# A change to a kernel

A Trainium2 kernel in raw Bass. Each change is traced through the code before it is run; then its result is given, and at the end why.

## The inputs

From the reference program:

~~~python
D_MODEL = 1024
BATCH = 1
SEQ = 256
DEPTH = 2
A_HEADS = 4
A_KEY_DIM = 128
A_VAL_DIM = 128
A_KEY_WIDTH = A_HEADS * A_KEY_DIM
A_WIDTH = A_HEADS * A_VAL_DIM
HGRN_CHUNK = 64
B_WIDTH = D_MODEL - A_WIDTH
B_BLOCKS = 8
B_BLOCK_DIM = B_WIDTH // B_BLOCKS
B_CONV = 4
RG_C = 8.0
C_HEADS = 16
C_HEAD_DIM = D_MODEL // C_HEADS
Q_BLOCK = 128
D_FF = 2816
FFN_CONV = 3
EPS = 1e-6
N_EVEN = (DEPTH + 1) // 2
N_ODD = DEPTH // 2
EVEN_SIZES = (A_KEY_WIDTH, A_KEY_WIDTH, A_WIDTH, A_WIDTH, B_WIDTH, B_WIDTH)
EVEN_IN = sum(EVEN_SIZES)
ODD_SIZES = (D_MODEL, D_MODEL, D_MODEL, C_HEADS)
ODD_IN = sum(ODD_SIZES)
N_MIXERS = 2
N_EVEN_2 = (DEPTH + 1) // 2
N_ODD_2 = DEPTH // 2
MLA_HEADS = 16
QK_NOPE = 64
QK_ROPE = 32
V_DIM = 64
Q_LORA = 384
KV_LORA = 256
MLA_IN = Q_LORA + KV_LORA + QK_ROPE
ROPE_THETA = 10000.0
NEG_INF = -1e30
S5_GROUP = 16
S5_GROUPS = D_MODEL // S5_GROUP
S5_STATE = 64
DT_MIN = 0.001
DT_MAX = 0.1
N_EXPERTS = 8
TOP_K = 2
D_FF_EXPERT = 3584
def setup_inputs(seed=0):
    out = dict(first_inputs(seed))
    for name, value in second_inputs(seed + 1).items():
        if name != "x":
            out[name + "_2"] = value
    return out
def setup_inputs(seed=0):
    import zlib
    import numpy as np
    out = dict(_drawn_inputs(seed))
    spreads = {}
    factors = {'hgrn_lb_logits': 4.924,
     'rg_ba': 8.0,
     'rg_bx': 8.0,
     'ffn_conv_b': 3.364,
     'mix_norm_2': 2.893,
     'mla_q_norm_2': 8.0,
     'mla_kv_norm_2': 5.224,
     's5_lambda_re_2': 64.0,
     's5_lambda_im_2': 26.824,
     's5_log_dt_2': 39.2,
     's5_b_re_2': 59.384,
     's5_b_im_2': 50.248,
     's5_c_re_2': 29.936,
     's5_c_im_2': 51.24,
     'ffn_norm_2': 3.825}
    for name, (base, spread) in spreads.items():
        noise = np.random.default_rng([zlib.crc32(name.encode()), seed]).standard_normal(out[name].shape)
        drawn = base * np.exp(spread * noise) if base else spread * noise
        out[name] = __import__('jax').numpy.asarray(drawn.astype(out[name].dtype))
    for name, factor in factors.items():
        out[name] = (out[name] * factor).astype(out[name].dtype)
    return out
~~~

## The kernel

This version passes the check below. Parts that the changes do not touch are left out, as marked.

~~~python
from contextlib import ExitStack
import numpy as np
import concourse.bass as bass
from concourse import mybir
P = 128
T = 256
D = 1024
KD = D // P
HEADS = 16
HD = D // HEADS
ROPE = 32
EPS = 1e-6
# ... lines 13 to 20 left out
EXPERTS = 8
# ... lines 22 to 31 left out
RING = 7
TURNS = FE_TILES // RING
ROUNDS = EXPERTS * TURNS
WEIGHTED_AT = 16
RETURN_AT = 16
ZEROED = 16 * (EXPERTS + 3)
CAP = 88
# ... lines 39 to 45 left out
TURN_B = float(np.float32(np.floor((2 * np.pi - TURN_A) * 2.0**21) / 2.0**21))
TURN_C = float(np.float32(2 * np.pi - TURN_A - TURN_B))
INV_TURN = float(np.float32(1 / (2 * np.pi)))
# ... lines 49 to 80 left out
FFN = {"ffn0": FF_TILES, "ffn1": FF_TILES, "ffn2": FF_TILES, "moe": EXPERTS * FE_TILES}
# ... lines 82 to 131 left out
def build_program(nc, a):
    ctx = ExitStack()
    with ctx:
# ... lines 135 to 152 left out
        wr = sb("wr", [P, KD, EXPERTS])
# ... lines 154 to 157 left out
        tiny = sb("tiny", [P, 24, 8])
        idx = sb("idx", [P, 2, 8], mybir.dt.uint32)
        col = sb("col", [P, 32])
        crowded = sb("crowded", [P, 1], mybir.dt.int32)
        pos_i = sb("pos_i", [1, T], mybir.dt.int32)
        rows_in = nc.dram_tensor("rows_in", (EXPERTS * T, D), F32, kind="Internal").ap()
        rows_out = nc.dram_tensor("rows_out", ((EXPERTS + 2) * CAP, D), F32, kind="Internal").ap()
# ... lines 165 to 169 left out
        before = cst[:, CST["before"]:CST["before"] + P]
# ... lines 171 to 195 left out
        def y_sum(d):
            return ps[:, d // 5, d % 5 * CAP:d % 5 * CAP + CAP]
        def pair(f, k):
            return ps[:, 4 + f % 2 * 2 + k, 0:T]
        def gate_up(f, k):
            if f % RING == RING - 1:
                return ps[:, 6, k * CAP:(k + 1) * CAP]
            return ps[:, 4 + f % RING % 2, k * CAP:(k + 1) * CAP]
# ... lines 204 to 250 left out
        moe_loaded = [sem(f"moe_loaded{i}") for i in range(RING)]
        moe_free = sem("moe_free")
        mo = {n: sem("mo_" + n) for n in (
            "sel", "pos", "posm", "flag", "hturned", "htaken", "pick", "gathered", "xready", "place",
# ... lines 255 to 312 left out
        xg = part(12, 3)[:, 0:KD * CAP].rearrange("p (a n) -> p a n", a=KD)
        first_picks = [part(i)[:, 0:2 * CAP].rearrange("p (g n) -> p g n", g=2) for i in (22, 23)]
        ye = part(18, 4)[0:CAP]
        weighted = part(17)[:, 0:2 * CAP].rearrange("p (g n) -> p g n", g=2)
        place = part(23)[0:CAP]
        ysum = part(26, 3)[:, 0:KD * CAP].rearrange("p (a n) -> p a n", a=KD)
# ... lines 319 to 322 left out
        k0T = part(37).rearrange("p (q n) -> p q n", q=KD)
        abar = mixT[:].rearrange("p a n -> p (a n)").rearrange("p (r t c) -> p r t c", r=2, t=S5_TILES)
        aT = proj[:, 8:16].rearrange("p a n -> p (a n)").rearrange("p (r q n) -> p r q n", r=2, q=KD)
        caT = part(12, 8).rearrange("p (r q n) -> p r q n", r=2, q=KD)
        xin = yT[:].rearrange("p a n -> p (a n)").rearrange("p (g d) -> p g d", g=2)
        spare = [part(20, 4), part(28, 4)]
        bexp = mixT[:].rearrange("p a n -> p (a n)").rearrange("p (r t c) -> p r t c", r=2, t=S5_TILES)
        bbar = proj[:, 8:16].rearrange("p a n -> p (a n)").rearrange("p (r t c) -> p r t c", r=2,
                                                                   t=S5_TILES)
        bT = vtok[:].rearrange("p r (q n) -> p r q n", n=P)
        cT = yT[:].rearrange("p a n -> p (a n)").rearrange("p (r q n) -> p r q n", r=2, q=KD)
        DT, LA, ANG, TRN, RED, MAG, SIN, ABS, COS, AR, AI, DEN, GR, GI, PHI, S1, AFULL, MAG2, PHI2 = range(19)
        (LMAX, LD0, LD1, LD2, LSUM, LREC, LB, OML, SPA, SPE, SPL, SPM, SP4, SP8, LG0, LG1, MX0, MX1,
         IX0, IX1, CB0, CB1, GA, GB) = range(24)
        scale_of = {"fox": 1.0, "mla": float(np.float32((HD + ROPE) ** -0.5))}
        at0 = {"fox": 0, "mla": HEADS}
        mix_at = {"fox": KD, "mla": 2 * KD}
        mix0 = {"even_out": 0, "odd_out": KD, "mla_o": 2 * KD}
        tile_slots = [(len(LOADED) - SLOTS + h // 2) % SLOTS for h in range(RING)]
        places = [slots[s][:, h % 2 * (UP + DOWN):(h % 2 + 1) * (UP + DOWN)]
                  for h, s in enumerate(tile_slots)]
        ups, downs = [x[:, 0:UP] for x in places], [x[:, UP:UP + DOWN] for x in places]
        hrow = proj[:, 8:16].rearrange("p a n -> p (a n)").rearrange("p (g d) -> p g d", g=2)
        xl = proj[0:CAP, 16:20].rearrange("p a n -> p (a n)")
        returned = [yT[:, 4:8].rearrange("p a n -> p (a n)"),
                    xbp[:].rearrange("p a n -> p (a n)")[:, 0:D],
                    rgw[:].rearrange("p k j n -> p (k j n)"), part(34, 4)]
        where = part(25)[:, 16:64].rearrange("p (n c) -> p n c", c=8)
        slot_row, back_row = idx[:, 0, 0:4], idx[:, 0, 4:8]
        no_rows = mixT[0:CAP, 0:4].rearrange("p a n -> p (a n)")
        block = ctx.enter_context(nc.Block())
        @block.sync
        def _(sp):
            for g in range(2):
                sp.dma_start(xin[:, g], a["x"][g]).then_inc(x_loaded[g], 16)
            sp.dma_start(cst[:, :], a["cst"]).then_inc(small_loaded, 16)
            sp.dma_start(vec[:, :], a["vec"]).then_inc(small_loaded, 16)
            first = UNIT_TILES // 2 * KD * P
            sp.wait_ge(slot_free, 1)
            sp.dma_start(slots[0][:, 0:first], a["w_even_in"][0, :, 0:first]).then_inc(first_loaded, 16)
            sp.dma_start(slots[0][:, first:], a["w_even_in"][0, :, first:]).then_inc(slot_loaded[0], 16)
            for name in STREAM:
                sizes, u0, w = phase_units(name), UNIT0[name], a["w_" + name]
                def load(u, unit, name=name, sizes=sizes, w=w, u0=u0):
                    sp.wait_ge(slot_free, unit + u0 + 1)
                    sp.dma_start(slots[(u0 + u) % SLOTS][:, 0:sizes[u]],
                                 w[bass.ds(unit, 1), :, 0:sizes[u]].rearrange("o p n -> p (o n)")
                                 ).then_inc(slot_loaded[(u0 + u) % SLOTS], 16)
                fours = len(sizes) // SLOTS if name in FFN and name != "ffn2" else 0
                if fours:
                    with sp.Fori(0, fours) as i:
                        for u in range(SLOTS):
                            load(u, i * SLOTS + u)
                for u in range(fours * SLOTS, len(sizes)):
                    if name == "even_in" and u == 0:
                        continue
                    load(u, u)
                    if name == "ffn2" and u == SLOTS - 1:
                        sp.wait_ge(x_ready, 6 * KD)
                        sp.dma_start(cT, a["s5_cT"]).then_inc(s5_loaded, 16)
                        sp.dma_start(bexp, a["s5_b"]).then_inc(s5_loaded, 16)
                    if name == "even_in" and u == 1:
                        for dst, small in ((rgw[:, :, :, :], "rgw"), (wf[:, :, :], "wf"),
                                           (wr[:, :, :], "wr"), (pos_i[:, :], "positions")):
                            sp.dma_start(dst, a[small]).then_inc(late_loaded, 16)
            def left(s):
                return SLOTS + max(n for n in range(len(LOADED)) if n % SLOTS == s) + 1
            def load_tile(h, unit):
                sp.dma_start(places[h], a["w_moe"][bass.ds(unit, 1), :, :].rearrange(
                                 "o p n -> p (o n)")).then_inc(moe_loaded[h], 16)
            for h in range(RING):
                sp.wait_ge(slot_free, left(tile_slots[h]))
                load_tile(h, h)
            with sp.Fori(1, ROUNDS) as i:
                for h in range(RING):
                    sp.wait_ge(moe_free, i * RING + h + 1)
                    load_tile(h, i * RING + h)
            sp.wait_ge(moe_free, ROUNDS * RING + 1)
            sp.dma_start(places[0][0:1, 0:P], a["w_moe"][0, 0:1, 0:P]).then_inc(moe_loaded[0], 16)
            for g in range(2):
# ... lines 403 to 408 stand in the diff
            pool.memset(ones[:, :], 1.0).then_inc(cleared, 1)
            pool.memset(xbp[:, :, 0:3], 0.0).then_inc(cleared, 1)
            pool.memset(no_rows, 0.0).then_inc(cleared, 1)
            pool.wait_ge(late_loaded, 16 * 4)
            pool.wait_ge(cleared, 3)
            for e in range(EXPERTS):
                pool.dma_start(rows_in[e * T:e * T + CAP, :], no_rows).then_inc(mo["scattered"], 16)
            for e in range(EXPERTS - 1, EXPERTS + 2):
                pool.dma_start(rows_out[e * CAP:(e + 1) * CAP, :], no_rows
                               ).then_inc(mo["scattered"], 16)
            pool.wait_ge(hg["scopied"], 2)
            pool.affine_select(out=sc, in_=sc, pattern=[[0, 16], [1, CHUNK]], base=0,
                               channel_multiplier=-1, compare_op=ALU.is_ge, fill=0.0
                               ).then_inc(hg["masked"], 1)
            pool.wait_ge(mix_ready, KD)
            for b in (0, 2):
                pool.tensor_copy(mask3[:, b * P:(b + 1) * P], mask).then_inc(at["maskmade"], 1)
            pool.memset(mask3[:, P:2 * P], 0.0).then_inc(at["maskmade"], 1)
            def load(e):
                if e > 2:
                    pool.wait_ge(mo["loaded"], 16 * (e - 2))
                n = CAP if e < EXPERTS else 1
                at_ = min(e, EXPERTS - 1) * T
                pool.dma_start(xl[0:n], rows_in[at_:at_ + n, :]).then_inc(mo["loaded"], 16)
            pool.wait_ge(mo["scattered"], ZEROED)
            pool.wait_ge(mo["rows"], 3)
            for n in range(4):
                pool.indirect_dma_start(
                    out=rows_in, out_offset=bass.IndirectOffsetOnAxis(ap=slot_row[:, n:n + 1], axis=0),
                    in_=hrow[:, n // 2], in_offset=None).then_inc(mo["scattered"], 16)
            pool.wait_ge(mo["scattered"], ZEROED + 16 * 4)
            load(2)
            for e in range(EXPERTS - 1):
                if e + 3 <= EXPERTS + 1:
                    pool.wait_ge(mo["gathered"], 2 * (e + 3))
                    load(e + 3)
                pool.wait_ge(mo["yeready"], 2 * e + 2)
                pool.dma_start(rows_out[e * CAP:(e + 1) * CAP, :], ye).then_inc(mo["ystored"], 16)
            pool.wait_ge(mo["ystored"], 16 * (EXPERTS - 1))
            for n in range(4):
                pool.indirect_dma_start(
                    out=returned[n], out_offset=None, in_=rows_out,
                    in_offset=bass.IndirectOffsetOnAxis(ap=back_row[:, n:n + 1], axis=0)
                    ).then_inc(mo["returned"], 16)
            pool.wait_ge(mo["returned"], 16 * 4)
        @block.scalar
        def _(act):
            own = Order(act, act_own)
            def squares(name, src, ready, first, at_=0):
                for c in range(dict(NORMS)[name]):
                    act.wait_ge(ready, first + c + 1)
                    act.activation(sq[:, at_ + c], src[:, c], ACT.Square).then_inc(sq_ready, 1)
            def root(name):
                n = NORM_NO[name]
                act.wait_ge(sum_ready, n + 1)
                if n:
                    act.wait_ge(rstd_ready, n)
                act.activation(rms[:, :], sum_of(name), ACT.Sqrt, bias=EPS,
                               scale=1.0 / (P * dict(NORMS)[name])).then_inc(rms_ready, 1)
            def pre_norm(name):
                squares(name, xT, x_ready, (X_VERSION[name] - 1) * KD)
                root(name)
            def late_norm(name, gain, i0, table=None):
                for c in range(KD):
                    act.wait_ge(x_ready, (X_VERSION[name] - 1) * KD + c + 1)
                    act.activation(hT[:, c], xT[:, c], ACT.Copy, scale=v(gain, i0 + c)
                                   ).then_inc(h_ready, 1)
                    act.activation(sq[:, c], xT[:, c], ACT.Square).then_inc(sq_ready, 1)
                root(name)
                if table:
                    act.activation(stat[:, 0, 0:1], ones[:, 0:1], table)
            def take(phase, i, dst, func=ACT.Copy, **kw):
                n = TILE0[phase] + i
                act.wait_ge(tile_ready, n + 1)
                src = (ps[:, 2 + n % 2, 0:T] if phase == "s5_in" else
                       glu_tile(i) if phase == "s5_glu" else
                       even_tile(i) if phase == "even_in" else work(n))
                act.activation(dst, src, func, **kw).then_inc(tile_taken, 1)
            def post_linear_norm(phase, name):
                for i in range(KD + 1):
# ... lines 489 to 685 left out
            def s5_parameters(k):
# ... lines 687 to 694 left out
                act.activation(s5p[:, COS], s5p[:, ABS], ACT.Sin, scale=-1.0,
                               bias=float(np.pi / 2)).then_inc(s5["trig"], 1)
            def mla():
# ... lines 698 to 705 left out
                act.activation(cos, mag_, ACT.Sin, scale=-1.0, bias=float(np.pi / 2)
# ... lines 707 to 722 left out
            def s5_mixer():
# ... lines 724 to 731 left out
                def sincos(q):
# ... lines 733 to 737 left out
                    act.activation(scs[q % 2], scs[q % 2], ACT.Sin, scale=-TWO_PI_SAFE,
                                   bias=float(np.pi / 2)).then_inc(s5["sincos"], 1)
# ... lines 740 to 792 left out
            def experts_gathered():
                with act.Fori(0, ROUNDS) as i:
                    for j in range(RING):
                        n = i * RING + (FT0["moe"] + j)
                        act.wait_ge(up_ready, 2 * n + 2)
                        act.activation(gbuf[j % 4][:, 0:CAP], gate_up(j, 0), ACT.Silu
                                       ).then_inc(gate_act, 1)
            def experts():
                act.wait_ge(mo["flag"], 1)
                with act.If(act.value_load(crowded[0:1, 0:1], min_val=0, max_val=1) == 1):
# ... lines 803 to 813 left out
                with act.Else():
                    experts_gathered()
                    act.activation(stat[:, 0, 0:1], ones[:, 0:1], ACT.Sqrt)
                    act.wait_ge(moe_free, RING + EXPERTS * FE_TILES)
                    act.activation(ysum[:, 5:8], ps[:, 1, 0:3 * CAP].rearrange("p (a n) -> p a n", a=3),
                                   ACT.Copy).then_inc(mo["yetaken"], 1)
                    act.wait_ge(mo["yturned"], 2 * EXPERTS)
                    act.wait_ge(mo["ystored"], 16 * (EXPERTS - 1))
                    act.activation(ye[:, 512:1024], ps[0:CAP, 7, :], ACT.Copy
# ... lines 823 to 887 left out
        def _(pe):
# ... lines 889 to 922 left out
            def linear(phase, src, ready, first, some=None, ring=WORK, bank0=4):
                tiles, k = LINEAR[phase]
                per = UNIT_TILES if k == KD else tiles
                for i in some or range(tiles):
# ... lines 927 to 938 left out
                    if i % per == per - 1 or i == tiles - 1:
                        pe.wait_ge(tile_ready, n + 1)
                        pe.sem_inc(slot_free, 1)
# ... lines 942 to 952 left out
            def feed_forward(phase):
# ... lines 954 to 1002 left out
                pe.sem_inc(slot_free, 1)
            def dense_seven(phase):
# ... lines 1005 to 1073 left out
                pe.sem_inc(slot_free, 1)
            def hgrn_rglru():
                tiles = LINEAR["even_in"][0]
                def project(i):
# ... lines 1078 to 1091 left out
                    if i % UNIT_TILES == UNIT_TILES - 1 or i == tiles - 1:
                        pe.wait_ge(tile_ready, i + 1)
                        pe.sem_inc(slot_free, 1)
# ... lines 1095 to 1241 left out
            def values(phase, src, k, n0):
                units = len(phase_units(phase))
                for half in range(2):
# ... lines 1245 to 1253 left out
                    if units == 2 or half == 1:
                        pe.wait_ge(at["vtile"], n0 + 2 * half + 2)
                        pe.sem_inc(slot_free, 1)
# ... lines 1257 to 1317 left out
            def s5_mixer():
# ... lines 1319 to 1352 left out
                def glu(i, chunks):
# ... lines 1354 to 1365 left out
                    if chunks[-1] == KD - 1:
                        m.then_inc(tile_ready, 1)
                        if i % UNIT_TILES == UNIT_TILES - 1 or i == 2 * KD - 1:
                            pe.wait_ge(tile_ready, n + 1)
                            pe.sem_inc(slot_free, 1)
                pe.wait_ge(s5["bbar"], 2)
                for n in range(16):
                    r, q = divmod(n, 8)
                    m = pe.transpose(ps[:, 4 + n // 4, (n % 4) * P:(n % 4 + 1) * P],
                                     bbar[:, r, 4 * q:4 * q + 4, :].rearrange("p t c -> p (t c)"),
                                     ident)
                    if n % 4 == 3:
                        m.then_inc(s5["bturned"], 1)
                pe.wait_ge(s5_loaded, 32)
                for r in range(2):
                    for q in range(KD):
                        for j in range(4):
                            k = 32 * j
                            m = pe.matmul(ps[k:k + 32, 1, r * T + q * 32:r * T + q * 32 + 32],
                                          bbar[:, r, 4 * q + j, :], cT[:, r, q, k:k + 32],
                                          start=r == q == 0, stop=True, skip_group_check=True)
                m.then_inc(s5["kernel"], 1)
                pe.wait_ge(s5["astep"], 2)
                for n in range(16):
                    r, q = divmod(n, 8)
                    if n % 4 == 0:
                        pe.wait_ge(s5["btaken"], n // 4 + 1)
                    m = pe.transpose(ps[:, 4 + n // 4, (n % 4) * P:(n % 4 + 1) * P],
                                     abar[:, r, 4 * q:4 * q + 4, :].rearrange("p t c -> p (t c)"),
                                     ident)
                    if n % 4 == 3:
                        m.then_inc(s5["bturned"], 1)
                projected((0,))
                pe.wait_ge(s5["btaken"], 8)
                pe.wait_ge(s5["cstep"], 2)
                inputs(0)
                pe.wait_ge(s5["kernel"], 2)
                for q in range(KD):
                    if q + 1 < KD:
                        projected((q + 1,))
                        inputs(q + 1)
                    if q == KD - 1:
                        glu(0, range(KD - 1))
                        glu(1, range(KD - 1))
                    outputs(q)
                glu(2, range(KD - 1))
                for i in range(3):
                    glu(i, (KD - 1,))
                for i in range(3, 2 * KD):
                    glu(i, range(KD))
                    if i % 2:
                        if i == 3:
                            pe.wait_ge(tile_taken, TILE0["s5_glu"] + 1)
                        turn_tokens(i // 2 - 1)
                turn_tokens(KD - 1)
            def turn_tokens(c):
                pe.wait_ge(x_ready, (X_VERSION["m3"] - 1) * KD + c + 1)
                if c == 4:
                    pe.wait_ge(mo["htaken"], 2)
                for g in range(2):
                    m = pe.transpose(turned_chunk(g, c), xT[:, c, g * P:(g + 1) * P], ident)
                if c % 4 == 3:
                    m.then_inc(mo["hturned"], 1)
                for g in range(2):
                    m = pe.matmul(ps[:, 2, g * 8:g * 8 + 8], xT[:, c, g * P:(g + 1) * P], wr[:, c, :],
                                  start=c == g == 0, stop=c == KD - 1, skip_group_check=True)
                if c == KD - 1:
                    m.then_inc(rt["logits"], 1)
            def router():
                pe.wait_ge(tile_taken, TILE0["s5_glu"] + 2 * KD)
                busy(4, 5)
                pe.wait_ge(mo["sel"], 2)
                both = sel[:].rearrange("p g n -> p (g n)")
                pe.matmul(ps[:, 3, 0:16], before, both, start=True, stop=False,
                          skip_group_check=True)
                for k in (8, 16):
                    pe.matmul(ps[:, 3, k:k + 8], ones[:, :], sel[:, 0], start=False, stop=k == 8,
                              skip_group_check=True)
                pe.matmul(ps[:, 3, 16:24], ones[:, :], sel[:, 1], start=False, stop=True,
                          skip_group_check=True).then_inc(mo["pos"], 1)
                for c in range(KD):
                    m = pe.matmul(ps[:, 6 + c // 4, c % 4 * P:c % 4 * P + P],
                                  v("final_norm", c).to_broadcast([P, P]), ident, start=True, stop=True,
                                  skip_group_check=True)
# ... lines 1450 to 1456 stand in the diff
                    for g in range(2):
                        m = pe.matmul(acc(e)[:, g * P:(g + 1) * P],
                                      tiny[:, CB0 + g, e:e + 1].to_broadcast([P, P]), ident,
                                      start=True, stop=True, skip_group_check=True)
                    if e % 2:
                        m.then_inc(rt["spread"], 1)
                pe.wait_ge(rt["taken"], 4)
                pe.wait_ge(rt["diag"], 2)
                for c in range(KD):
                    for g in range(2):
                        m = pe.matmul(ps[:, 4 + c // 2, c % 2 * T + g * P:c % 2 * T + (g + 1) * P],
                                      vtok[:, g, c * P:(c + 1) * P], mixd[g], start=True, stop=True,
                                      skip_group_check=True)
                    if c % 2:
                        m.then_inc(rt["hturned"], 1)
                pe.wait_ge(rt["taken"], 4 + KD)
                for b in range(4):
                    pe.matmul(ps[:, b, 0:1], ident, mask[:, 0:1], start=True, stop=False,
                              skip_group_check=True)
                with pe.Fori(0, EXPERTS) as e:
                    def up(f):
                        pe.wait_ge(moe_loaded[f % RING], e * (16 * TURNS) + 16 * (f // RING + 1))
                        for k in range(2):
                            for c in range(KD):
                                o = (k * KD + c) * P
                                m = pe.matmul(pair(f, k), ups[f % RING][:, o:o + P], hT[:, c],
                                              start=c == 0, stop=c == KD - 1, skip_group_check=True)
                            m.then_inc(up_ready, 1)
                    def down(f):
                        pe.wait_ge(hid_ready, e * FE_TILES + (FT0["moe"] + f + 1))
                        for d in range(KD):
                            m = pe.matmul(acc(d), downs[f % RING][:, d * P:(d + 1) * P], hid[f % 4],
                                          start=False, stop=False, skip_group_check=True)
                        m.then_inc(moe_free, 1)
                    up(0)
                    for f in range(FE_TILES):
                        if f + 1 < FE_TILES:
                            up(f + 1)
                        down(f)
                pe.wait_ge(moe_free, RING + EXPERTS * FE_TILES)
                pe.sem_inc(acc_ready, KD)
                pe.wait_ge(x_ready, X_VERSION["mf"] * KD)
                for c in range(KD):
                    for g in range(2):
                        m = pe.transpose(out_chunk(g, c), xT[:, c, g * P:(g + 1) * P], ident)
                    if c % 4 == 3:
                        m.then_inc(out_turned, 1)
            def experts_gathered():
                def gather(e):
                    pe.wait_ge(mo["pick"], 2 * e + 2)
                    for b in range(2):
                        for k in range(4):
                            c = 4 * b + k
                            for g in range(2):
                                for s in range(0, P, STRIP):
                                    m = pe.matmul(ps[s:s + STRIP, 2 * e + b, k * CAP:(k + 1) * CAP],
                                                  vtok[:, g, c * P + s:c * P + s + STRIP],
                                                  first_picks[e][:, g], start=g == 0, stop=g == 1,
                                                  skip_group_check=True)
                        m.then_inc(mo["gathered"], 1)
                def turn_rows(loads):
                    pe.wait_ge(mo["loaded"], loads)
                    for b in range(2):
                        for k in range(4):
                            for s in range(0, P, STRIP):
                                o = (4 * b + k) * P + s
                                m = pe.matmul(ps[s:s + STRIP, 2 + b, k * CAP:(k + 1) * CAP],
                                              xl[:, o:o + STRIP], ident[0:CAP, 0:CAP],
                                              start=True, stop=True, skip_group_check=True)
                        m.then_inc(mo["gathered"], 1)
                def turn_sums(copies):
                    pe.wait_ge(mo["yetaken"], copies)
                    for d in range(KD):
                        m = pe.transpose(ps[0:CAP, 6 + d // 4, d % 4 * P:d % 4 * P + P],
                                         ysum[:, d], ident)
                        if d % 4 == 3:
                            m.then_inc(mo["yturned"], 1)
                def turn_place():
                    pe.wait_ge(mo["weighted"], 2)
                    for g in range(2):
                        m = pe.transpose(ps[0:CAP, 2, g * P:(g + 1) * P], weighted[:, g], ident)
# ... lines 1538 to 1542 left out
                def up(j, loads, inputs=None):
                    pe.wait_ge(moe_loaded[j], loads)
# ... lines 1545 to 1554 left out
                def down(j, hids):
                    pe.wait_ge(hid_ready, hids)
                    for d in range(KD):
                        for s in range(0, P, STRIP):
                            o = d * P + s
                            m = pe.matmul(y_sum(d)[s:s + STRIP], downs[j][:, o:o + STRIP],
                                          hid[j % 4][:, 0:CAP], start=False, stop=False,
# ... lines 1562 to 1582 left out
                with pe.Fori(0, EXPERTS) as e:
# ... lines 1584 to 1591 left out
                pe.wait_ge(mo["yeready"], 2 * EXPERTS - 1)
# ... lines 1593 to 1595 left out
            def experts():
                pe.sem_inc(moe_free, RING)
# ... lines 1598 to 1600 left out
                with pe.If(pe.value_load(crowded[0:1, 0:1], min_val=0, max_val=1) == 0):
# ... lines 1602 to 1604 left out
            pe.sem_inc(slot_free, SLOTS)
# ... lines 1606 to 1641 left out
        def _(dve):
# ... lines 1643 to 1839 left out
            def feed_forward(phase, conv):
# ... lines 1841 to 1879 left out
                if phase == "moe":
                    with dve.Fori(0, EXPERTS) as e:
# ... lines 1882 to 2087 left out
            def s5_mixer():
# ... lines 2089 to 2110 left out
                    dve.wait_ge(s5["bu"], q + 1)
                    own.mark(dve.tensor_tensor(E, ur, sin_, ALU.mult))
                    own.mark(dve.tensor_tensor(B, ui, sin_, ALU.mult))
                    dve.wait_ge(s5["sincos"], 2 * q + 2)
                    own.mark(dve.tensor_tensor(C, ui, cos_, ALU.mult))
                    dve.tensor_tensor(A, ur, cos_, ALU.mult).then_inc(s5["rotated"], 1)
                    if q + 1 < KD:
                        if q:
                            dve.wait_ge(s5["state"], q)
                        turns(q + 1)
                    own.wait()
                    if q + 1 < KD:
                        phase(q + 1)
                    own.mark(dve.tensor_tensor(flat(C), flat(C), flat(E), ALU.subtract))
                    dve.wait_ge(s5["rotated"], q + 1)
                    own.mark(dve.tensor_tensor(flat(A), flat(A), flat(B), ALU.add))
                    own.wait()
                    for src, dst in ((A, B), (C, E)):
                        for j in range(4):
                            own.mark(dve.tensor_tensor_scan(
                                dst[:, j],
                                s5p[:, MAG2, 4 * q + j:4 * q + j + 1].to_broadcast([P, PAIRS]),
                                src[:, j], 0.0, ALU.mult, ALU.add))
                    if q:
                        skip(q - 1)
                    own.wait()
                    dve.tensor_tensor(flat(A), flat(B), flat(cos_), ALU.mult)
                    own.mark(dve.scalar_tensor_tensor(out=flat(C), in0=flat(E), scalar=-1.0,
                                                      in1=flat(sin_), op0=ALU.mult, op1=ALU.mult))
                    own.wait()
                    dve.scalar_tensor_tensor(out=flat(B), in0=flat(B), scalar=-1.0,
                                             in1=flat(sin_), op0=ALU.mult, op1=ALU.mult)
                    dve.scalar_tensor_tensor(out=flat(E), in0=flat(E), scalar=-1.0,
                                             in1=flat(cos_), op0=ALU.mult, op1=ALU.mult
                                             ).then_inc(s5["state"], 1)
                skip(KD - 1)
                dve.tensor_tensor(wr[:, :, :], wr[:, :, :], v("ffn_norm", 8, KD).rearrange(
                    "p (c o) -> p c o", o=1).to_broadcast([P, KD, EXPERTS]), ALU.mult
                    ).then_inc(rt["weights"], 1)
                dve.wait_ge(rt["weights"], 1)
                for c in range(KD):
                    dve.wait_ge(tile_taken, TILE0["s5_glu"] + 2 * c + 2)
                    step(dve.tensor_tensor(mixT[:, c], mixT[:, c], sq[:, c], ALU.mult))
                    dve.tensor_tensor(xT[:, c], xT[:, c], mixT[:, c], ALU.add).then_inc(x_ready, 1)
            def skip(q):
                dve.wait_ge(s5["y"], q + 1)
                dve.scalar_tensor_tensor(out=sq[:, q], in0=proj[:, q], scalar=v("s5_d", q),
                                         in1=ps[:, q % 2, 0:T], op0=ALU.mult, op1=ALU.add
                                         ).then_inc(s5["ysum"], 1)
            def router():
                dve.wait_ge(rt["logits"], 1)
                ix = tiny[:, IX0:IX0 + 2, :]
                lg = [col[:, 8 + 8 * g:16 + 8 * g] for g in range(2)]
                dve.tensor_copy(col[:, 8:24], ps[:, 2, 0:16]).then_inc(rt["sums"], 1)
                dve.wait_ge(rt["sums"], 1)
                for g in range(2):
                    own.mark(dve.max(tiny[:, MX0 + g, :], lg[g]))
                own.wait()
                for g in range(2):
                    own.mark(dve.max_index(idx[:, g, :], tiny[:, MX0 + g, :], lg[g]))
                own.wait()
                step(dve.tensor_copy(ix, idx[:, :, :]))
                for g in range(2):
                    own.mark(dve.tensor_scalar(tiny[:, LD0 + g, :], iota8, tiny[:, IX0 + g, 1:2], None,
                                               ALU.is_equal))
                own.wait()
                for g in range(2):
                    dve.scalar_tensor_tensor(out=sel[:, g], in0=iota8, scalar=tiny[:, IX0 + g, 0:1],
                                             in1=tiny[:, LD0 + g, :], op0=ALU.is_equal, op1=ALU.add
                                             ).then_inc(mo["sel"], 1)
                dve.wait_ge(rt["root"], 2)
                step(dve.reciprocal(col[:, 2:4], col[:, 0:2]))
                for g in range(2):
                    dve.tensor_scalar(tiny[:, GA, g:g + 1], tiny[:, MX0 + g, 1:2],
                                      tiny[:, MX0 + g, 0:1], col[:, 2 + g:3 + g], ALU.subtract,
                                      ALU.mult).then_inc(rt["diff"], 1)
                dve.wait_ge(mo["sel"], 2)
                dve.wait_ge(mo["pos"], 1)
                own.mark(dve.tensor_reduce(tiny[:, LMAX, 0:1], ps[:, 3, 16:24], AX.X, ALU.max))
                own.mark(dve.scalar_tensor_tensor(
                    out=posm[:].rearrange("p g n -> p (g n)"), in0=ps[:, 3, 0:16], scalar=1.0,
                    in1=sel[:].rearrange("p g n -> p (g n)"), op0=ALU.add, op1=ALU.mult))
                own.wait()
                dve.tensor_scalar(crowded[:, :], tiny[:, LMAX, 0:1], float(CAP), None, ALU.is_gt
                                  ).then_inc(mo["flag"], 1)
                dve.tensor_scalar(posm[:], posm[:], -1.0, None, ALU.add).then_inc(mo["posm"], 2)
                dve.wait_ge(mo["posm"], 2)
                picks(0)
                picks(1)
                dve.wait_ge(rt["exp"], 1)
                step(dve.tensor_scalar(tiny[:, GB, 0:2], tiny[:, GA, 0:2], 1.0, None, ALU.add))
                step(dve.reciprocal(tiny[:, GB, 0:2], tiny[:, GB, 0:2]))
                step(dve.tensor_tensor(tiny[:, GA, 0:2], tiny[:, GA, 0:2], tiny[:, GB, 0:2],
                                       ALU.mult))
                for g in range(2):
                    own.mark(dve.tensor_scalar(tiny[:, LG0 + g, :], iota8, tiny[:, IX0 + g, 0:1],
                                               tiny[:, GB, g:g + 1], ALU.is_equal, ALU.mult))
                    own.mark(dve.tensor_scalar(tiny[:, LD0 + g, :], iota8, tiny[:, IX0 + g, 1:2],
                                               tiny[:, GA, g:g + 1], ALU.is_equal, ALU.mult))
                own.wait()
                for g in range(2):
                    dve.tensor_tensor(tiny[:, CB0 + g, :], tiny[:, LG0 + g, :], tiny[:, LD0 + g, :],
                                      ALU.add).then_inc(rt["comb"], 1)
                dve.wait_ge(rt["comb"], 2)
                slot_rows()
            def slot_rows():
                for g in range(2):
                    for k in range(2):
                        own.mark(dve.scalar_tensor_tensor(
                            out=where[:, 2 * g + k, :], in0=iota8, scalar=tiny[:, IX0 + g, k:k + 1],
                            in1=posm[:, g], op0=ALU.is_equal, op1=ALU.mult))
                own.wait()
                step(dve.tensor_reduce(where[:, 4, 0:4], where[:, 0:4, :], AX.X, ALU.add))
                for at_, rows in ((0, T), (4, CAP)):
                    own.mark(dve.scalar_tensor_tensor(
                        out=where[:, 5, at_:at_ + 4].rearrange("p (g k) -> p g k", g=2),
                        in0=tiny[:, IX0:IX0 + 2, 0:2], scalar=float(rows),
                        in1=where[:, 4, 0:4].rearrange("p (g k) -> p g k", g=2),
                        op0=ALU.mult, op1=ALU.add))
                own.wait()
                dve.tensor_copy(idx[:, 0, :], where[:, 5, :]).then_inc(mo["rows"], 1)
            def picks(e):
                count = cst[:, CST["time"] + T // 2:CST["time"] + T // 2 + CAP]
                for g in range(2):
                    dve.tensor_scalar(first_picks[e][:, g], count, posm[:, g, e:e + 1], col[:, 2 + g:3 + g],
                                      ALU.is_equal, ALU.mult).then_inc(mo["pick"], 1)
            def final_norm():
                for g in range(2):
                    dve.wait_ge(fin["root"], g + 1)
                    step(dve.reciprocal(col[:, 6 + g:7 + g], col[:, 4 + g:5 + g]))
                    for half in range(2):
                        dve.scalar_tensor_tensor(
                            out=tokens(2 * g + half), in0=tokens(2 * g + half),
                            scalar=col[:, 6 + g:7 + g], in1=gain_row[:, half * 512:(half + 1) * 512],
                            op0=ALU.mult, op1=ALU.mult).then_inc(out_taken, 1)
            def experts_gathered():
                count = cst[:, CST["time"] + T // 2:CST["time"] + T // 2 + CAP]
                def take_input(e):
                    for b in range(2):
                        dve.wait_ge(mo["gathered"], 2 * e + b + 1)
                        dve.tensor_tensor(
                            xg[:, 4 * b:4 * b + 4],
                            ps[:, (2 if e else 0) + b, 0:4 * CAP].rearrange("p (c n) -> p c n", c=4),
                            v("ffn_norm", 8 + 4 * b, 4).rearrange("p (c o) -> p c o", o=1
                                                                  ).to_broadcast([P, 4, CAP]),
                            ALU.mult).then_inc(mo["xready"], 1)
                def weights(e):
                    for g in range(2):
                        dve.tensor_scalar(weighted[:, g], count, posm[:, g, e:e + 1],
                                          tiny[:, CB0 + g, e:e + 1], ALU.is_equal, ALU.mult
                                          ).then_inc(mo["weighted"], 1)
                def hidden(e, f):
                    n = e * FE_TILES + FT0["moe"] + f
                    dve.wait_ge(gate_act, n + 1)
                    dve.tensor_tensor(hid[f % RING % 4][:, 0:CAP], gbuf[f % RING % 4][:, 0:CAP],
                                      gate_up(f, 1), ALU.mult).then_inc(hid_ready, 1)
                def take_sums(e):
                    dve.wait_ge(moe_free, RING + (e + 1) * FE_TILES)
                    for d, n in ((0, 5), (5, 3))[0:1 if e == EXPERTS - 1 else 2]:
                        dve.tensor_copy(ysum[:, d:d + n], ps[:, d // 5, 0:n * CAP].rearrange(
                            "p (a n) -> p a n", a=n)).then_inc(mo["yetaken"], 1)
                def take_turned(e):
                    if e:
                        dve.wait_ge(mo["ystored"], 16 * e)
                    for b in range(1 if e == EXPERTS - 1 else 2):
                        dve.wait_ge(mo["yturned"], 2 * e + b + 1)
                        dve.tensor_copy(ye[:, b * 512:(b + 1) * 512],
                                        ps[0:CAP, 6 + b, :]
# ... lines 2279 to 2289 left out
                for e in range(EXPERTS):
                    for f in range(FE_TILES):
                        if f % RING == 0 and (f < FE_TILES - RING or e == EXPERTS - 1):
                            if f == 0:
                                dve.wait_ge(mo["xready"], 2 * TURNS * e + 2)
                            dve.sem_inc(mo["xready"], 2)
                        if f == FE_TILES - 1 and e < EXPERTS - 1:
# ... lines 2297 to 2305 left out
                        if e == EXPERTS - 2 and f == WEIGHTED_AT:
                            weights(e + 1)
                        if e == EXPERTS - 1 and RETURN_AT <= f < RETURN_AT + 4:
# ... lines 2309 to 2312 left out
                take_turned(EXPERTS - 1)
                dve.wait_ge(mo["pturned"], 1)
                dve.tensor_copy(place, ps[0:CAP, 2, 0:T]).then_inc(mo["place"], 1)
                for n in range(4):
                    add(n, 4 + n).then_inc(fin["tokens"], 1)
            def experts():
                with dve.If(dve.value_load(crowded[0:1, 0:1], min_val=0, max_val=1) == 1):
                    dve.sem_inc(mo["rows"], 2)
                    dve.sem_inc(mo["yeready"], 2 * EXPERTS)
                    dve.sem_inc(dve_own, 4)
# ... lines 2323 to 2345 left out
            own.mark(dve.tensor_tensor(tiny[:, LMAX, 0:4], v("lb_logits", 0, 4), v("lb_logits", 4, 4),
                                       ALU.max))
            own.wait()
            step(dve.tensor_tensor(tiny[:, LMAX, 0:4], tiny[:, LMAX, 0:4], v("lb_logits", 8, 4),
                                   ALU.max))
            for r in range(3):
                dve.tensor_tensor(tiny[:, LD0 + r, 0:4], v("lb_logits", 4 * r, 4),
                                  tiny[:, LMAX, 0:4], ALU.subtract).then_inc(lead_dve, 1)
# ... lines 2354 to 2415 left out
def layouts(i):
# ... lines 2417 to 2446 left out
    w = np.empty((EXPERTS, FE_TILES, P, 3, KD, P), np.float32)
    for k, name in enumerate(("moe_w_gate_2", "moe_w_up_2")):
        w[:, :, :, k] = i[name][0].reshape(EXPERTS, KD, P, FE_TILES, P).transpose(0, 3, 2, 1, 4)
    w[:, :, :, 2] = i["moe_w_down_2"][0].reshape(EXPERTS, FE_TILES, P, KD, P)
    f["w_moe"] = w.reshape(EXPERTS * FE_TILES, P, UP + DOWN)
    f["wr"] = i["moe_w_router_2"][0].reshape(KD, P, EXPERTS).transpose(1, 0, 2)
# ... lines 2453 to 2510 left out
~~~

## The check

Each version is built for the chip and then run in the instruction-level simulator with its race detector on. The run must end, and the outputs must be finite and agree with the reference within bounds. A version can fail by a data race, a semaphore race, a deadlock, NaN or inf, wrong values, a read of memory that it has not written, or a refusal by the build. The simulator fills memory that was never written with NaN and refuses most reads of bytes that still belong to an earlier tile.

## Change 1, to the kernel above

~~~diff
--- before.py
+++ after.py
@@ -403,6 +403,7 @@
                 sp.wait_ge(out_taken, 2 * (g + 1))
                 sp.dma_start(a["out"][g], proj[:, 0:8].rearrange("p a n -> p (a n)")[
                     :, g * D:(g + 1) * D]).then_inc(out_stored, 16)
+            sp.wait_ge(moe_loaded[0], 16 * (ROUNDS + 1))
             sp.wait_ge(out_stored, 32)
         @block.gpsimd
         def _(pool):
@@ -1450,7 +1451,7 @@
                     if c % 4 == 3:
                         m.then_inc(fin["row"], 1)
             def experts_dense():
-                pe.sem_inc(mo["gathered"], 2 * EXPERTS)
+                pe.sem_inc(mo["gathered"], 2 * EXPERTS + 2)
                 pe.wait_ge(rt["comb"], 2)
                 pe.wait_ge(fin["rowtaken"], 2)
                 for e in range(EXPERTS):
~~~

### Trace

1. The hunks.
 - Hunk 1 (sync engine): one new line, `sp.wait_ge(moe_loaded[0], 16 * (ROUNDS + 1))`, placed after the output stores and before `sp.wait_ge(out_stored, 32)`. It touches semaphore `moe_loaded[0]` only; no buffer or bank.
 - Hunk 2 (TensorE, `experts_dense`): `pe.sem_inc(mo["gathered"], 2 * EXPERTS)` becomes `2 * EXPERTS + 2`, that is 16 becomes 18. It touches semaphore `gathered` only.

2. Can the new wait ever be met? `D_FF_EXPERT = 3584` gives 28 tiles of 128, so with `RING = 7`, `TURNS` is 4 and `ROUNDS` is 8 * 4 = 32. The threshold is 16 * 33 = 528. The increments of `moe_loaded[0]`, each 16:
 - the opening loop, `load_tile(h, h)` with h = 0: value 16;
 - `with sp.Fori(1, ROUNDS)`: i = 1 brings 32, i = 16 brings 272, i = 31 brings 512;
 - the closing DMA `places[0][0:1, 0:P]` with `.then_inc(moe_loaded[0], 16)`: 528.

 That is 1 + 31 + 1 = 33 DMAs, exactly 528. All are issued by the same engine above the new line, so none is behind the wait. Met exactly, with no remainder.

3. Does something before the new line depend on what follows it? Only `sp.wait_ge(out_stored, 32)` follows, and its two stores were issued earlier. The closing DMA's own gate is `sp.wait_ge(moe_free, ROUNDS * RING + 1)` = 225. `pe.sem_inc(moe_free, RING)` gives 7, and 224 `down` calls bring 231 on the dense path; the gathered path has `act.wait_ge(moe_free, RING + EXPERTS * FE_TILES)` = 231 as well. So 225 is passed before the end on either path. No cycle arises.

4. Could different increments meet the wait? The Trainium skill's page on DMA warns that two DMAs in flight on one semaphore can make an intermediate value mean nothing. Here 528 is the sum of every increment, so it is reached only when all 33 DMAs have posted in full. Which arrives last does not matter. The loads are also spaced: round i, tile 0 waits for `moe_free` of i * 7 + 1, for example 8 at i = 1, 113 at i = 16, 218 at i = 31, each one `down` beyond the previous use of that place. In the dense loop `up` waits for `moe_loaded` before such a `down`. The gathered `up` body is partly left out, but its first line is `pe.wait_ge(moe_loaded[j], loads)`. A wait adds no increment or clear, so earlier waits keep their meaning.

5. Is 16 versus 18 right for `gathered`? The consumer is Pool: `for e in range(EXPERTS - 1)`, `if e + 3 <= EXPERTS + 1`, `pool.wait_ge(mo["gathered"], 2 * (e + 3))`.
 - e = 0 waits for 6, then `load(3)`.
 - e = 3 waits for 12, then `load(6)`.
 - e = 6 has 9 <= 9, waits for 18, then `load(9)`.

 The old dense increment of 16 stops short of 18, so Pool would stay blocked there; the new 18 meets the last wait exactly. The suspicion that the larger count overshoots closes on that line.

6. What does Pool newly do on the dense path? `load(9)` first waits for `loaded` at 16 * 7 = 112, the seven loads 2 to 8, so its write of one row of `xl` follows theirs. It takes `at_ = 7 * 256 = 1792`, row 1792, inside the 2048 rows of `rows_in` and zeroed by the e = 7 store of `no_rows`. Then `yeready` needs at most 2 * 6 + 2 = 14, and DVE gives 16. That dense path continues.

7. Which path runs? The flag is `ALU.is_gt` against `CAP` = 88, and TensorE tests it with `pe.value_load(...) == 0` for the gathered side. Before the change the dense side leaves Pool at 18 with only 16 supplied, so the passing version must have taken the gathered side. Router inputs and flag code are unaltered, hence the gathered side runs again, and hunk 2's increment is not executed.

8. Is the gathered side's own count of `gathered` altered? `gather` and `turn_rows` are untouched; the lines calling them are left out, and nothing in the diff reaches them.

9. Legality: `wait_ge` on the sync engine and `sem_inc` with a constant on TensorE are forms already printed for those engines; no operand, tile or space is added.

10. Weighing: the riskiest new access is the sync engine's wait for 528, closed by the DMA to `places[0][0:1, 0:P]`, the thirty-third increment. The other hunk repairs an untaken branch. No fault is found; the forecast is that the version passes.

Verdict before the run: it passes the check (chance of passing: 96 in 100).

### Result

The version passed the check. It also gave the right result on a Trainium2 chip.

## Why change 1 passed

A near version failed with a semaphore race:

~~~text
SemaphoreRace: The program ends on core 0 but no engine of the core is ordered after these semaphore increments. Wait for each on core 0 before the program ends (a plain Pool drain also waits for Pool's own DMAs):
  semaphore $223 moe_loaded0: SP (I-320) (incremented it to 528)
~~~

From that version to this one:

~~~diff
--- before.py
+++ after.py
@@ -404,4 +404,5 @@
                 sp.dma_start(a["out"][g], proj[:, 0:8].rearrange("p a n -> p (a n)")[
                     :, g * D:(g + 1) * D]).then_inc(out_stored, 16)
+            sp.wait_ge(moe_loaded[0], 16 * (ROUNDS + 1))
             sp.wait_ge(out_stored, 32)
         @block.gpsimd
@@ -2192,5 +2193,5 @@
                     in1=sel[:].rearrange("p g n -> p (g n)"), op0=ALU.add, op1=ALU.mult))
                 own.wait()
-                dve.tensor_scalar(crowded[:, :], tiny[:, LMAX, 0:1], 10.0, None, ALU.is_gt
+                dve.tensor_scalar(crowded[:, :], tiny[:, LMAX, 0:1], float(CAP), None, ALU.is_gt
                                   ).then_inc(mo["flag"], 1)
                 dve.tensor_scalar(posm[:], posm[:], -1.0, None, ALU.add).then_inc(mo["posm"], 2)
~~~

Hunk 1 could most easily have broken by waiting for a value never reached. `ROUNDS` is 8 * 4 = 32, and `moe_loaded[0]` gets 1 + 31 + 1 = 33 increments of 16, ending at exactly 528. All are issued by the sync engine above the wait, so it ends.

The rule that decides the case comes from the near version's message: a DMA's semaphore increment must have an engine ordered after it before the program ends. With the threshold at `10.0`, that run very likely set `crowded` and took the dense branch. There `up` waits at most for 7 * 64 + 16 * 4 = 512, so the closing DMA to `places[0][0:1, 0:P]`, which raises the count to 528, had no waiter. The message names that value. `sp.wait_ge(moe_loaded[0], 16 * (ROUNDS + 1))` supplies one on either branch.

The kernel before the change has the same closing DMA and no such line, yet passed with `float(CAP)`. Likely a gathered `up(j, loads, inputs)` call, in left-out lines, waits for 528 there. The version with both this wait and the `10.0` threshold: not run.

Hunk 2 makes the dense branch supply 18, the value that Pool's last wait, `2 * (e + 3)` at e = 6, needs.

The trace in hindsight. The forecast was right. Step 2 decided it, counting 33 increments to exactly 528.

Step 4 is false in "each one `down` beyond the previous use of that place": the wait for 8 is `RING` 7 plus one, the first `down` itself, which is the previous use of place 0; 113 and 218 follow the same way.

The trace never saw what hunk 1 protects: on the dense branch no `up` waits past 512. The near version's run supplies that. That the near version reached its end is consistent with step 5: 18 releases Pool.

Step 7 inferred the gathered branch from the 16 against 18, with lines left out; step 8 also rested on left-out lines. The pass fits both.

To carry over. When a kernel ends with an extra prefetch DMA shared by two runtime branches, check on each branch that some engine waits for the semaphore's final value, and recount that the added wait equals the sum of all increments.
